# A change to a kernel

A Trainium2 kernel in Tile for eight cores. Each change is traced through the code before it is run; then its result is given, and at the end why.

## The reference

~~~python
import math
import jax, jax.numpy as jnp
from jax import lax
import numpy as np
D_MODEL = 1024
BATCH = 1
SEQ = 256
DEPTH = 2
N_SELF = DEPTH // 2
N_CROSS = DEPTH - N_SELF
N_DENSE = (DEPTH + 1) // 2
N_MOE = DEPTH // 2
CONV_WIDTH = 3
N_HEADS = 16
HEAD_DIM = D_MODEL // N_HEADS
BLOCK_Q = 128
D_FF = 2816
D_FF_EXPERT = 2816
N_EXPERTS = 8
TOP_K = 2
RMS_EPS = 1e-6
kernel_name = "yoco_shortconv_stickbreaking_moe"
def rms_norm(x, g):
    xf = x.astype(jnp.float32)
    y = xf * lax.rsqrt(jnp.mean(xf * xf, axis=-1, keepdims=True) + RMS_EPS)
    return (y * g.astype(jnp.float32)).astype(x.dtype)
def swiglu(h, w_gu, w_down):
    gate, up = jnp.split(h @ w_gu, 2, axis=-1)
    return (jax.nn.silu(gate) * up) @ w_down
def short_conv_mixer(h, w_in, conv_w, w_out):
    c_gate, val, b_gate = jnp.split(h @ w_in, 3, axis=-1)
    u = c_gate * val
    conv = lax.conv_general_dilated(
        u, conv_w[:, None, :].astype(u.dtype), window_strides=(1,),
        padding=[(CONV_WIDTH - 1, 0)], dimension_numbers=('NWC', 'WIO', 'NWC'),
        feature_group_count=D_MODEL)
    return (b_gate * conv) @ w_out
def stick_breaking_attention(q, k, v):
    seq = q.shape[1]
    scale = 1.0 / math.sqrt(HEAD_DIM)
    outs = []
    for blk in range(seq // BLOCK_Q):
        t0 = blk * BLOCK_Q
        t1 = t0 + BLOCK_Q
        qb = q[:, t0:t1].astype(jnp.float32)
        kb = k[:, :t1].astype(jnp.float32)
        vb = v[:, :t1]
        z = jnp.einsum('bqhd,bshd->bhqs', qb, kb) * scale
        t_idx = t0 + jnp.arange(BLOCK_Q)[:, None]
        s_idx = jnp.arange(t1)[None, :]
        causal = s_idx < t_idx
        log_1m_beta = jnp.where(causal, jax.nn.log_sigmoid(-z), 0.0)
        suffix = lax.cumsum(log_1m_beta, axis=3, reverse=True) - log_1m_beta
        attn = jnp.where(causal, jnp.exp(jax.nn.log_sigmoid(z) + suffix), 0.0)
        outs.append(jnp.einsum('bhqs,bshd->bqhd', attn.astype(vb.dtype), vb))
    return jnp.concatenate(outs, axis=1)
def moe_swiglu(h, w_router, w_gu, w_down):
    logits = (h @ w_router).astype(jnp.float32)
    top_val, top_idx = lax.top_k(logits, TOP_K)
    top_w = jax.nn.softmax(top_val, axis=-1)
    gates = jnp.sum(jax.nn.one_hot(top_idx, N_EXPERTS, dtype=jnp.float32) * top_w[..., None], axis=1)
    y = jnp.zeros_like(h)
    for e in range(N_EXPERTS):
        y = y + gates[:, e:e + 1].astype(h.dtype) * swiglu(h, w_gu[e], w_down[e])
    return y
def setup_float32(seed: int = 0) -> dict:
    key = jax.random.key(0)
    ks = jax.random.split(key, 16)
    f32 = jnp.float32
    d = D_MODEL
    def nrm(k, shape, fan_in):
        return jax.random.normal(k, shape, f32) * (fan_in ** -0.5)
    def gain(k, shape):
        return 1.0 + 0.02 * jax.random.normal(k, shape, f32)
    return {
        "x": jax.random.normal(ks[0], (BATCH, SEQ, d), f32),
        "g_mix": gain(ks[1], (DEPTH, d)),
        "g_ffn": gain(ks[2], (DEPTH, d)),
        "g_final": gain(ks[3], (d,)),
        "a_w_in": nrm(ks[4], (N_SELF, d, 3 * d), d),
        "a_conv_w": nrm(ks[5], (N_SELF, CONV_WIDTH, d), CONV_WIDTH),
        "a_w_out": nrm(ks[6], (N_SELF, d, d), d),
        "g_kv": gain(ks[7], (d,)),
        "w_kv": nrm(ks[8], (d, 2 * d), d),
        "b_w_q": nrm(ks[9], (N_CROSS, d, d), d),
        "b_w_o": nrm(ks[10], (N_CROSS, d, d), d),
        "ffn_w_gu": nrm(ks[11], (N_DENSE, d, 2 * D_FF), d),
        "ffn_w_down": nrm(ks[12], (N_DENSE, D_FF, d), D_FF),
        "moe_w_router": nrm(ks[13], (N_MOE, d, N_EXPERTS), d),
        "moe_w_gu": nrm(ks[14], (N_MOE, N_EXPERTS, d, 2 * D_FF_EXPERT), d),
        "moe_w_down": nrm(ks[15], (N_MOE, N_EXPERTS, D_FF_EXPERT, d), D_FF_EXPERT),
    }
def reference_float32(x, g_mix, g_ffn, g_final, a_w_in, a_conv_w, a_w_out, g_kv, w_kv,
              b_w_q, b_w_o, ffn_w_gu, ffn_w_down, moe_w_router, moe_w_gu, moe_w_down):
    bsz, seq, d = x.shape
    k_shared = None
    v_shared = None
    for i in range(DEPTH):
        if i < N_SELF:
            h = rms_norm(x, g_mix[i])
            x = x + short_conv_mixer(h, a_w_in[i], a_conv_w[i], a_w_out[i])
        else:
            if i == N_SELF:
                kv = rms_norm(x, g_kv) @ w_kv
                k_shared, v_shared = jnp.split(kv, 2, axis=-1)
                k_shared = k_shared.reshape(bsz, seq, N_HEADS, HEAD_DIM)
                v_shared = v_shared.reshape(bsz, seq, N_HEADS, HEAD_DIM)
            j = i - N_SELF
            h = rms_norm(x, g_mix[i])
            q = (h @ b_w_q[j]).reshape(bsz, seq, N_HEADS, HEAD_DIM)
            o = stick_breaking_attention(q, k_shared, v_shared).reshape(bsz, seq, d)
            x = x + o @ b_w_o[j]
        h = rms_norm(x, g_ffn[i])
        if i % 2 == 0:
            x = x + swiglu(h, ffn_w_gu[i // 2], ffn_w_down[i // 2])
        else:
            m = i // 2
            y = moe_swiglu(h.reshape(bsz * seq, d), moe_w_router[m], moe_w_gu[m], moe_w_down[m])
            x = x + y.reshape(bsz, seq, d)
    return rms_norm(x, g_final)
_drawn_inputs = setup_float32
def setup_float32(seed=0):
    import zlib
    import numpy as np
    out = dict(_drawn_inputs(seed))
    spreads = {}
    factors = {}
    for name, (base, spread) in spreads.items():
        noise = np.random.default_rng([zlib.crc32(name.encode()), seed]).standard_normal(out[name].shape)
        drawn = base * np.exp(spread * noise) if base else spread * noise
        out[name] = __import__('jax').numpy.asarray(drawn.astype(out[name].dtype))
    for name, factor in factors.items():
        out[name] = (out[name] * factor).astype(out[name].dtype)
    return out
def setup_inputs():
    return {k: jnp.asarray(v).astype(jnp.bfloat16) for k, v in setup_float32(0).items()}
def reference(**inputs):
    out = reference_float32(**{k: v.astype(jnp.float32) for k, v in inputs.items()})
    return jax.tree.map(lambda v: v.astype(jnp.bfloat16), out)
~~~

## The kernel

This version passes the check below. Parts that the changes do not touch are left out, as marked.

~~~python
import numpy as np
import concourse.bass as bass
from concourse import mybir
F32 = mybir.dt.float32
BF = mybir.dt.bfloat16
U32 = mybir.dt.uint32
AF = mybir.ActivationFunctionType
ALU = mybir.AluOpType
AX = mybir.AxisListType
CORES = ("core_a", "core_b", "hbm")
G = [list(range(8))]
NEG = -1.0e30
DEPTH = 4
LNEXP = "natural_log_exp_and_others"
def input_shard_spec():
    return {
        "a_w_out": (None, None, CORES),
        "a_conv_w": (None, None, CORES),
        "b_w_q": (None, None, CORES),
        "b_w_o": (None, None, CORES),
        "ffn_w_down": (None, CORES, None),
        "moe_w_router": (None, CORES, None),
        "moe_w_gu": (None, CORES, None, None),
        "moe_w_down": (None, CORES, None, None),
        "g_ffn": (None, CORES),
    }
def kernel(tc, ins, outs):
# ... lines 28 to 36 left out
    eid = nc.inline_tensor(
        np.repeat(np.arange(8, dtype=np.float32)[:, None], 128, 1)[:, :, None].copy(), "eid"
    )
    with (
        tc.sbuf_pool(name="w", bufs=1) as wp,
        tc.sbuf_pool(name="a", bufs=1) as ap,
        tc.sbuf_pool(name="rot", bufs=2) as rp,
        tc.psum_pool(name="ps", bufs=5) as pp,
        tc.psum_pool(name="ps2", bufs=1) as pq,
    ):
        keep = tc.keep_in_program_order
        def table(name):
            tc.keep_in_program_order(nc.scalar.preload_act_table_set(name))
        pid = nc.sync.partition_id()
        def psum(name):
            return pp.tile([128, 512], F32, name=name, tag="mm")
        def aux(name):
            return pq.tile([128, 512], F32, name=name, tag="aux", bufs=2)
        stream = []
        def wload(dst, src):
            d = nc.sync.dma_start(out=dst, in_=src)
            if len(stream) >= DEPTH:
                tc.add_manual_dep(d.ins, stream[-DEPTH].ins.name, sync_dep, reason="pace")
            stream.append(d)
            return d
        x = ins["x"][0]
        xt = ap.tile([128, 2, 1024], BF, name="xt", tag="xt")
        nc.sync.dma_start(out=xt[:, 0, :], in_=x[0:128, :])
        nc.scalar.dma_start(out=xt[:, 1, :], in_=x[128:256, :])
        gst = ap.tile([24, 128], BF, name="gst")
# ... lines 67 to 69 left out
        onesb = ap.tile([128, 128], BF, name="onesb")
        nc.vector.memset(onesb[:], 1.0)
        ones512 = onesb[:].unsqueeze(1).broadcast_to([128, 4, 128])
        def warm(n):
            d = pq.tile([128, 512], F32, name="warm", tag="warm")
            for _ in range(n):
                tc.keep_in_program_order(
                    nc.tensor.matmul(d[:].rearrange("p (a b) -> p a b", a=4), onesb[:], ones512, start=True, stop=True)
                )
        warm(9)
        win = wp.tile([128, 8, 3, 128], BF, name="win")
# ... lines 81 to 85 left out
        gst2 = ap.tile([5, 128], BF, name="gst2")
        nc.sync.dma_start(out=gst2[0:3, :], in_=ins["a_conv_w"][0])
        nc.sync.dma_start(out=gst2[3:5, :], in_=ins["g_ffn"][:, :])
        xs = ap.tile([128, 2, 128], BF, name="xs")
# ... lines 90 to 93 left out
        wout = wp.tile([128, 8, 128], BF, name="wout")
# ... lines 95 to 97 left out
        wfg = wp.tile([128, 8, 2, 352], BF, name="wfg")
# ... lines 99 to 103 left out
        wfd = wp.tile([128, 3, 1024], BF, name="wfd")
# ... lines 105 to 107 left out
        wkv = wp.tile([128, 8, 2, 128], BF, name="wkv")
        ksrc = ins["w_kv"].rearrange("(k p) (t c) -> p k t c", p=128, t=2)
        wq = wp.tile([128, 8, 128], BF, name="wq")
        qsrc = ins["b_w_q"][0].rearrange("(k p) c -> p k c", p=128)
        wo = wp.tile([128, 8, 128], BF, name="wo")
# ... lines 113 to 121 left out
        wr = ap.tile([128, 8], BF, name="wr")
        nc.sync.dma_start(out=wr[:], in_=ins["moe_w_router"][0])
        gfs = ap.tile([128, 128], BF, name="gfs")
# ... lines 125 to 128 left out
        gf1 = ap.tile([128, 128], BF, name="gf1")
        wload(gf1[:], ins["g_ffn"][1:2, :].broadcast_to([128, 128]))
        ecol = ap.tile([128, 1], F32, name="ecol")
        nc.sync.dma_start(out=ecol[:], in_=eid[bass.ds(pid, 1)].rearrange("o p f -> (o p) f"))
        sel = ap.tile([72, 9], F32, name="sel")
        nc.sync.dma_start(out=sel[:], in_=seld[:, :])
        sel_l = sel[:]
        mgu = wp.tile([128, 8, 5632], BF, name="mgu")
# ... lines 137 to 147 left out
        ):
            k0 = 0
            for tag, n in parts:
                if (g, tag) == (3, "wfd"):
                    off = 6
                else:
                    off = 0
                    t = wp.tile([128, 12 if tag == "wfd" else n, 256], BF, name="mdn_" + tag, tag=tag)
# ... lines 156 to 167 left out
        def tri(name, dt, fill, keep, base, cm, step, op):
            t = ap.tile([128, 128], dt, name=name)
            nc.gpsimd.memset(t[:], keep)
            nc.gpsimd.affine_select(
                out=t[:], in_=t[:], compare_op=op, fill=fill, base=base, pattern=[[step, 128]], channel_multiplier=cm
            )
            return t
        identb = tri("identb", BF, 0.0, 1.0, 0, 1, -1, ALU.is_equal)
        identf = tri("identf", F32, 0.0, 1.0, 0, 1, -1, ALU.is_equal)
        onesf = ap.tile([128, 128], F32, name="onesf")
        nc.vector.memset(onesf[:], 1.0)
        nones = ap.tile([128, 128], BF, name="nones")
        nc.vector.memset(nones[:], -1.0)
        mean8 = ap.tile([8, 128], F32, name="mean8")
        nc.vector.memset(mean8[:], 1.0 / 1024)
        ntri = tri("ntri", BF, 0.0, -1.0, 0, 1, -1, ALU.is_ge)
        mask = tri("mask", BF, 0.0, NEG, 0, 1, -1, ALU.is_ge)
        utri = tri("utri", BF, 0.0, 1.0, 0, -1, 1, ALU.is_gt)
        iot = ap.tile([128, 256], BF, name="iot")
        nc.gpsimd.iota(iot[:], pattern=[[1, 256]], base=0, channel_multiplier=0, allow_small_or_imprecise_dtypes=True)
        eps = ap.tile([128, 1], F32, name="eps")
        nc.vector.memset(eps[:], 1e-6)
        def rstd_of(dst, mean):
            nc.scalar.activation(dst, mean, AF.Ln, bias=eps[: dst.shape[0], :])
            nc.scalar.activation(dst, dst, AF.Exp, scale=-0.5)
        ssq0 = ap.tile([128, 2], F32, name="ssq0")
        junk = ap.tile([128, 1024], BF, name="junk", tag="ys")
        hT = ap.tile([128, 8, 256], BF, name="hT", tag="b4")
        tps = []
        for j in range(2):
            tp = pp.tile([128, 8, 128], BF, name="tp", tag="mm")
# ... lines 199 to 201 left out
        gps = pq.tile([128, 1024], BF, name="gps", tag="aux", bufs=2)
        nc.tensor.transpose(gps[:, 0:24], gst[:], identb[0:24, 0:24])
        warm(4)
        gv = ap.tile([128, 24], F32, name="gv")
        nc.vector.tensor_copy(gv[:], gps[:, 0:24])
        for kh in range(2):
            ks = slice(kh * 4, kh * 4 + 4)
            for j in range(2):
                nc.vector.tensor_tensor(
                    hT[:, ks, j * 128 : (j + 1) * 128],
                    tps[j][:, ks, :],
                    gv[:, ks].unsqueeze(2).broadcast_to([128, 4, 128]),
                    ALU.mult,
                )
        for j in range(2):
            nc.scalar.activation(junk[:], xt[:, j, :], AF.Square, accum_out=ssq0[:, j : j + 1])
        rs0 = ap.tile([128, 2], F32, name="rs0")
        nc.vector.tensor_scalar_mul(ssq0[:], ssq0[:], 1.0 / 1024)
        rstd_of(rs0[:], ssq0[:])
        dg = ap.tile([128, 2, 128], F32, name="dg", tag="dg")
        for j in range(2):
            nc.scalar.mul(dg[:, j, :], identf[:], rs0[:, j : j + 1])
        pin = []
        for t in range(3):
# ... lines 226 to 229 left out
            if t == 0:
# ... lines 231 to 234 left out
                gps2 = pq.tile([128, 1024], BF, name="gps2", tag="aux", bufs=2)
                nc.tensor.transpose(gps2[:, 0:5], gst2[:], identb[0:5, 0:5])
                gv2 = ap.tile([128, 5], F32, name="gv2")
                nc.scalar.copy(gv2[:], gps2[:, 0:5])
        rbq = ap.tile([128, 256], F32, name="rbq", tag="g1", bufs=2)
        nc.scalar.activation(rbq[:], psb[:, 0:256], AF.Square)
        rb0 = ap.tile([128, 256], F32, name="rb0", tag="rb", bufs=2)
        nc.scalar.copy(rb0[:], psb[:, 0:256])
        t1 = ap.tile([128, 256], F32, name="t1", tag="g1", bufs=2)
        u = ap.tile([128, 258], F32, name="u")
# ... lines 245 to 247 left out
        cv = ap.tile([128, 256], F32, name="cv", tag="u1", bufs=2)
        nc.vector.tensor_scalar_mul(cv[:], u[:, 2:258], gv2[:, 2:3])
        nc.vector.scalar_tensor_tensor(cv[:], u[:, 1:257], gv2[:, 1:2], cv[:], ALU.mult, ALU.add)
        nc.vector.scalar_tensor_tensor(cv[:], u[:, 0:256], gv2[:, 0:1], cv[:], ALU.mult, ALU.add)
        t3 = ap.tile([128, 256], F32, name="t3", tag="sg", bufs=2)
        nc.vector.tensor_mul(t3[:], pin[2][:, 0:256], rb0[:])
        ym = ap.tile([128, 256], BF, name="ym", tag="mine", bufs=2)
        nc.vector.tensor_mul(ym[:], cv[:], t3[:])
        def exchange(mine, stat=None, rows=0, a2a=False, shape=(8, 256), dt=BF, nwarm=8):
            dst = rp.tile([128, *shape], dt, name="recv", tag="recv")
            bufs = [dst[:]]
            st = None
            if stat is not None:
                st = rp.tile([72, 256], F32, name="strecv", tag="strecv")[0 : 8 * rows, :]
                bufs.append(st)
            with tc.collective(replica_groups=G, shared_outs=bufs, sems=len(bufs)) as cc:
                kw = dict(rearrange="R p S f -> S p R f") if a2a else dict(repeat="R p f -> S p R f")
                cc.remote_dma_broadcast_einops(dst[:], mine, remote_sem=cc.sems[0], **kw)
                if stat is not None:
                    cc.remote_dma_broadcast_einops(st, stat, remote_sem=cc.sems[1], repeat="R p f -> S (R p) f")
                if nwarm:
                    warm(nwarm)
                for s, b in zip(cc.sems, bufs):
                    cc.wait_inc(s, 16, acquire=[b])
            return dst, st
        def stat_row(name, xT):
            sq = ap.tile([128, 256], BF, name="sq", tag="sq")
            nc.scalar.activation(sq[:], xT, AF.Square)
            p = aux("pst")
            nc.tensor.matmul(p[0:1, 0:256], onesb[:, 0:1], sq[:], start=True, stop=True)
            st = ap.tile([9, 256], F32, name=name, tag="st", bufs=2)[0:1, :]
            nc.scalar.copy(st, p[0:1, 0:256])
            return st
        def bcast_rstd(name, lhsT, st):
            p = aux("pbc")
            nc.tensor.matmul(p[:, 0:256], lhsT, st, start=True, stop=True)
            rb = ap.tile([128, 256], F32, name=name, tag="rb", bufs=2)
            rstd_of(rb[:], p[:, 0:256])
            return rb
        yall, _ = exchange(ym[:], nwarm=14)
        xres = ap.tile([128, 256], F32, name="xres", tag="xres")
        xg = ap.tile([128, 256], F32, name="xg", tag="xg")
        txs = pq.tile([128, 1024], BF, name="txs", tag="aux", bufs=2)
        for j in range(2):
            nc.tensor.transpose(txs[:, j * 128 : (j + 1) * 128], xs[:, j, :], identb[:])
        nc.scalar.copy(xres[:], txs[:, 0:256])
        nc.scalar.mul(xg[:], txs[:, 0:256], gv2[:, 3:4])
# ... lines 295 to 297 left out
        x1g = ap.tile([128, 256], BF, name="x1g", tag="mine", bufs=2)
        nc.vector.scalar_tensor_tensor(x1g[:], p[:, 0:256], gv2[:, 3:4], xg[:], ALU.mult, ALU.add)
        x1T = ap.tile([128, 256], F32, name="x1T", tag="xT", bufs=2)
        nc.vector.tensor_add(x1T[:], p[:, 0:256], xres[:])
        st1 = stat_row("st1", x1T[:])
        h1, s1 = exchange(x1g[:], st1, 1, nwarm=6)
        aT = ap.tile([128, 3, 256], BF, name="aT", tag="aT")
        for m in range(3):
            c0, c1 = m * 128, min(352, m * 128 + 128)
            w = c1 - c0
            pg = psum("pg")
            for k in range(8):
                nc.tensor.matmul(pg[:w, 0:256], wfg[:, k, 0, c0:c1], h1[:, k, :], start=(k == 0), stop=(k == 7))
            if m == 0:
                rb1 = bcast_rstd("rb1", mean8[:], s1)
                table("silu_and_others")
            pu = psum("pu")
            for k in range(8):
                nc.tensor.matmul(pu[:w, 0:256], wfg[:, k, 1, c0:c1], h1[:, k, :], start=(k == 0), stop=(k == 7))
            g1 = ap.tile([128, 256], F32, name="g1", tag="g1", bufs=2)
            sg = ap.tile([128, 256], F32, name="sg", tag="sg", bufs=2)
            u1 = ap.tile([128, 256], F32, name="u1", tag="u1", bufs=2)
# ... lines 320 to 323 left out
        dpart = ap.tile([128, 8, 256], BF, name="dpart", tag="b4")
        for m2 in range(4):
# ... lines 326 to 338 left out
            if m2 % 2 == 0:
                nc.vector.tensor_copy(dst, p[:])
            else:
                nc.scalar.copy(dst, p[:])
        table(LNEXP)
        dall, _ = exchange(dpart[:], a2a=True, nwarm=9)
        for k in range(8):
            keep(nc.vector.tensor_scalar_mul(wkv[:, k], wkv[:, k], gv[:, 16 + k : 17 + k]))
            keep(nc.scalar.mul(wq[:, k], wq[:, k], gv[:, 8 + k : 9 + k]))
        p = psum("px2")
        for k in range(8):
            nc.tensor.matmul(p[:, 0:256], identb[:], dall[:, k, :], start=(k == 0), stop=(k == 7))
        x2b = ap.tile([128, 256], BF, name="x2b", tag="mine", bufs=2)
        nc.vector.tensor_add(x2b[:], p[:, 0:256], x1T[:])
        x2T = ap.tile([128, 256], F32, name="x2T", tag="xT", bufs=2)
        nc.vector.tensor_add(x2T[:], p[:, 0:256], x1T[:])
        st2 = stat_row("st2", x2T[:])
        h2, s2 = exchange(x2b[:], st2, 1, nwarm=6)
        x2g = ap.tile([128, 256], F32, name="x2g", tag="xg")
        nc.vector.tensor_scalar_mul(x2g[:], x2T[:], gv2[:, 4:5])
        x2t = ap.tile([128, 256], F32, name="x2t", tag="xres")
        ptt = aux("ptt")
# ... lines 361 to 363 left out
        pk = psum("pk")
        for k in range(8):
            nc.tensor.matmul(pk[:, 0:256], wkv[:, k, 0, :], h2[:, k, :], start=(k == 0), stop=(k == 7))
        rb2 = bcast_rstd("rb2", mean8[:], s2)
        pqr = psum("pqr")
        for k in range(8):
            nc.tensor.matmul(pqr[:, 0:256], wq[:, k, :], h2[:, k, :], start=(k == 0), stop=(k == 7))
        ptk = aux("ptk")
        for j in range(2):
            nc.tensor.matmul(
                ptk[:, j : j + 1], s2[:, j * 128 : (j + 1) * 128], mean8[:, 0:1], start=True, stop=True
            )
        rt2 = ap.tile([128, 2], F32, name="rt2")
        rstd_of(rt2[:], ptk[:, 0:2])
        kT = ap.tile([128, 256], BF, name="kT")
        qT = ap.tile([128, 256], BF, name="qT")
        vv = ap.tile([128, 2, 128], BF, name="vv")
        nc.vector.tensor_mul(kT[:], pk[:, 0:256], rb2[:])
        nc.vector.scalar_tensor_tensor(qT[:], pqr[:, 0:256], 0.125, rb2[:], ALU.mult, ALU.mult)
        za, zb = [], []
        for h in range(2):
            sl = slice(h * 64, h * 64 + 64)
            z0 = psum("z0")
            z1 = psum("z1")
            nc.tensor.matmul(z0[:, 0:256], kT[sl, 0:128], qT[sl, :], start=True, stop=False)
            nc.tensor.matmul(z0[:, 0:128], identb[:], mask[:], start=False, stop=True)
            nc.tensor.matmul(z1[:, 0:128], kT[sl, 128:256], qT[sl, 128:256], start=True, stop=False)
            nc.tensor.matmul(z1[:, 0:128], identb[:], mask[:], start=False, stop=True)
            za.append(z0)
            zb.append(z1)
        pv = psum("pv")
        for j in range(2):
            for k in range(8):
# ... lines 397 to 403 left out
        warm(4)
        sps = []
        for h in range(2):
            ab = ap.tile([128, 384], F32, name="ab", tag="ab", bufs=2)
            nc.scalar.activation(ab[:, 0:256], za[h][:, 0:256], AF.Abs)
            nc.scalar.activation(ab[:, 256:384], zb[h][:, 0:128], AF.Abs)
            nc.scalar.activation(ab[:], ab[:], AF.Exp, scale=-1.0)
            nc.scalar.activation(ab[:], ab[:], AF.Ln, bias=1.0)
            sp = ap.tile([128, 384], BF, name="sp", tag="sp", bufs=2)
            nc.vector.scalar_tensor_tensor(sp[:, 0:256], za[h][:, 0:256], 0.0, ab[:, 0:256], ALU.max, ALU.add)
            nc.vector.scalar_tensor_tensor(sp[:, 256:384], zb[h][:, 0:128], 0.0, ab[:, 256:384], ALU.max, ALU.add)
            sps.append(sp)
        for j in range(2):
            nc.vector.tensor_scalar_mul(vv[:, j, :], pv[:, j * 128 : (j + 1) * 128], rt2[:, j : j + 1])
        po = aux("poh")
        omine = ap.tile([128, 256], BF, name="omine", tag="mine", bufs=2)
        for h in range(2):
            sl = slice(h * 64, h * 64 + 64)
            sp = sps[h]
            nc.tensor.matmul(
                za[h][:, 0:256], ntri[:], sp[:, 0:256], start=False, stop=True, skip_group_check=True
            )
            nc.tensor.matmul(
                za[h][:, 128:256], nones[:], sp[:, 256:384], start=False, stop=True, skip_group_check=True
            )
            nc.tensor.matmul(
                zb[h][:, 0:128], ntri[:], sp[:, 256:384], start=False, stop=True, skip_group_check=True
            )
            at = ap.tile([128, 384], BF, name="at", tag="at", bufs=2)
            nc.scalar.activation(at[:, 0:256], za[h][:, 0:256], AF.Exp)
            nc.scalar.activation(at[:, 256:384], zb[h][:, 0:128], AF.Exp)
            nc.tensor.matmul(po[sl, 0:256], vv[:, 0, sl], at[:, 0:256], start=True, stop=False)
            nc.tensor.matmul(po[sl, 128:256], vv[:, 1, sl], at[:, 256:384], start=False, stop=True)
        nc.vector.tensor_copy(omine[:], po[:, 0:256])
        oall, _ = exchange(omine[:], nwarm=9)
        wl = ap.tile([128, 9], F32, name="wl")
        nc.vector.memset(wl[:], 0.0)
        keep(nc.vector.tensor_copy(wl[:, 0:8], wr[:]))
        on9 = ap.tile([128, 9], BF, name="on9")
        nc.vector.memset(on9[:], 0.0)
        nc.vector.memset(on9[:, 8:9], 1.0)
        p = psum("pwo")
        for k in range(8):
            nc.tensor.matmul(p[:, 0:256], wo[:, k, :], oall[:, k, :], start=(k == 0), stop=(k == 7))
# ... lines 448 to 457 left out
        x3T = ap.tile([128, 256], F32, name="x3T", tag="sg", bufs=2)
        nc.vector.tensor_add(x3T[:], p[:, 0:256], x2T[:])
        sq3 = ap.tile([128, 256], BF, name="sq3", tag="sq")
        nc.scalar.activation(sq3[:], x3T[:], AF.Square)
        x3f = ap.tile([128, 256], F32, name="x3f", tag="g1", bufs=2)
        nc.vector.scalar_tensor_tensor(x3f[:], p[:, 0:256], gv2[:, 4:5], x2g[:], ALU.mult, ALU.add)
        x3t = ap.tile([128, 256], F32, name="x3t")
        nc.vector.tensor_add(x3t[:], pt[:, 0:256], x2t[:])
        x3g = ap.tile([128, 2, 128], BF, name="x3g", tag="mine", bufs=2)
        nc.vector.tensor_tensor(
            x3g[:],
            x3t[:].rearrange("p (j d) -> p j d", j=2),
            gf1[:].unsqueeze(1).broadcast_to([128, 2, 128]),
            ALU.mult,
        )
        pl = aux("pl")
        nc.tensor.matmul(pl[0:9, 0:256], wl[:], x3f[:], start=True, stop=False)
        nc.tensor.matmul(pl[0:9, 0:256], on9[:], sq3[:], start=False, stop=True)
        st3 = ap.tile([9, 256], F32, name="st3", tag="st", bufs=2)
        nc.scalar.copy(st3[:], pl[0:9, 0:256])
        h3, s3 = exchange(x3g[:].rearrange("p j d -> p (j d)"), st3[:], 9, nwarm=6)
        lg = ap.tile([128, 2, 9], F32, name="lg")
# ... lines 480 to 486 left out
        rt3 = ap.tile([128, 2], F32, name="rt3")
        rstd_of(rt3[:], lg[:, :, 8])
        m8 = ap.tile([128, 2, 8], F32, name="m8")
        i8 = ap.tile([128, 2, 8], U32, name="i8")
# ... lines 491 to 493 left out
        eq = ap.tile([128, 2, 2], F32, name="eq")
        nc.vector.tensor_scalar(eq[:], i8[:, :, 0:2], ecol[:], None, ALU.is_equal)
        selb = ap.tile([128, 2], BF, name="selb")
# ... lines 497 to 504 left out
        cnti = ap.tile([1, 2], mybir.dt.int32, name="cnti")
# ... lines 506 to 515 left out
        def dcopy(i, out, in_):
            d = nc.vector.tensor_copy(out.shape_from_register(srd[i]), in_.shape_from_register(srd[i]))
            tc.add_manual_dep(d.ins, msd.ins.name, nosync, reason="shape")
        def dact(out, in_, func):
            d = nc.scalar.activation(out.shape_from_register(sra), in_.shape_from_register(sra), func)
            tc.add_manual_dep(d.ins, msa.ins.name, nosync, reason="shape")
        def dmm(i, out, lhsT, rhs, **kw):
            d = nc.tensor.matmul(out.shape_from_register(sr[i]), lhsT, rhs.shape_from_register(sr[i]), **kw)
            tc.add_manual_dep(d.ins, ms[i].ins.name, nosync, reason="shape")
        pen = ap.tile([128, 2], F32, name="pen")
        nc.vector.tensor_scalar(pen[:], selb[:], -4096.0, 4096.0, ALU.mult, ALU.add)
        pos = ap.tile([128, 2], F32, name="pos")
        nc.vector.tensor_add(pos[:], ppos[:, 0:2], pen[:])
        Pm = ap.tile([128, 2, 256], BF, name="Pm", tag="ab", bufs=2)
# ... lines 530 to 533 left out
        dd = ap.tile([128, 2], F32, name="dd")
        nc.vector.tensor_sub(dd[:], m8[:, :, 1], m8[:, :, 0])
        nc.vector.tensor_mul(dd[:], dd[:], rt3[:])
        ex = ap.tile([128, 2], F32, name="ex")
        nc.scalar.activation(ex[:], dd[:], AF.Exp)
        table("silu_and_others")
        w1 = ap.tile([128, 2], F32, name="w1")
        nc.vector.tensor_scalar_add(w1[:], ex[:], 1.0)
        nc.vector.reciprocal(w1[:], w1[:])
        w2 = ap.tile([128, 2], F32, name="w2")
        nc.vector.tensor_mul(w2[:], ex[:], w1[:])
        gate = ap.tile([128, 2], F32, name="gate")
# ... lines 546 to 548 left out
        hs = ap.tile([128, 8, 256], BF, name="hs", tag="xt")
# ... lines 550 to 566 left out
        PG = ap.tile([128, 2, 256], BF, name="PG", tag="ab", bufs=2)
# ... lines 568 to 571 left out
        ea = wp.tile([128, 22, 256], BF, name="ea", tag="wfg")
        sgs, ups = [], []
        for i in range(2):
            sgs.append(ap.tile([128, 512], BF, name="sgm", tag="sg", bufs=2))
            ups.append(ap.tile([128, 512], BF, name="upm", tag="g1", bufs=2))
# ... lines 577 to 597 left out
        pgT = pq.tile([128, 1024], BF, name="pgT", tag="aux", bufs=2)
# ... lines 599 to 603 left out
        PGT = ap.tile([128, 2, 256], BF, name="PGT")
        nc.vector.tensor_copy(PGT[:].rearrange("p a b -> p (a b)"), pgT[:, 0:512])
        table(LNEXP)
        yT = ap.tile([128, 8, 256], BF, name="yT", tag="b4")
        keep(nc.gpsimd.memset(yT[:], 0.0))
        py = {}
        def down(db, k0, k1):
            if k0 == 0:
                py[db] = psum("py")
            for k in range(k0, k1):
                dmm(
                    0,
                    py[db][:, 0:256],
                    mdn[db // 2, k][:, (db % 2) * 128 : (db % 2) * 128 + 128],
                    ea[:, k, :],
                    start=(k == 0),
                    stop=(k == 21),
                )
            if k1 == 22:
                dcopy(0, yT[:, db, :], py[db][:, 0:256])
        ys = ap.tile([128, 2, 1024], BF, name="ys", tag="ys")
        big = ap.tile([1, 1], F32, name="big")
# ... lines 626 to 629 left out
        def turn(n):
            tp = pq.tile([128, 2, 4, 128], BF, name="tpy", tag="aux", bufs=2)
            for i in range(4):
                for h in range(2):
                    nc.tensor.transpose(tp[:, h, i, :], yT[:, n * 4 + i, h * 128 : (h + 1) * 128], identb[:])
            nc.vector.tensor_copy(ys[:, 0, n * 512 : n * 512 + 512], tp[:, 0].rearrange("p a b -> p (a b)"))
            nc.scalar.copy(ys[:, 1, n * 512 : n * 512 + 512], tp[:, 1].rearrange("p a b -> p (a b)"))
        for db in range(3):
            down(db, 0, 20)
        for db in range(3):
            down(db, 20, 22)
        for db in range(3, 6):
            down(db, 0, 22)
        turn(0)
        for db in range(6, 8):
            down(db, 0, 22)
        turn(1)
        yp = ap.tile([128, 8, 2, 128], BF, name="yp", tag="xt")
        for n in range(2):
            for j in range(2):
                p = psum("pc")
                nc.tensor.matmul(
                    p[:], PGT[:, 0, j * 128 : (j + 1) * 128], ys[:, 0, n * 512 : n * 512 + 512], start=True, stop=False
                )
                dmm(
# ... lines 655 to 663 left out
                if j == 0:
                    nc.vector.tensor_copy(dst, src)
                else:
                    nc.scalar.copy(dst, src)
        yr, _ = exchange(yp[:].rearrange("p s j d -> p s (j d)"), a2a=True)
        p = psum("px4")
        for k in range(8):
            nc.tensor.matmul(p[:, 0:256], identb[:], yr[:, k, :], start=(k == 0), stop=(k == 7))
        x4 = ap.tile([128, 256], F32, name="x4", tag="u1", bufs=2)
        nc.vector.tensor_add(x4[:], p[:, 0:256], x3t[:])
        pay = ap.tile([128, 130], F32, name="pay")
# ... lines 675 to 680 left out
        for j in range(2):
            sqj = ap.tile([128, 128], F32, name="sqj", tag="sqj", bufs=2)
            nc.scalar.activation(
                sqj[:], x4[:, j * 128 : (j + 1) * 128], AF.Square, accum_out=pay[:, 128 + j : 129 + j]
            )
        fin, _ = exchange(pay[:], shape=(8, 130), dt=F32, nwarm=0)
        sf = ap.tile([128, 2], F32, name="sf")
        nc.vector.tensor_reduce(sf[:], fin[:, :, 128:130].rearrange("p r j -> p j r"), AX.X, ALU.add)
        rf = ap.tile([128, 2], F32, name="rf")
        nc.vector.tensor_scalar_mul(sf[:], sf[:], 1.0 / 1024)
        rstd_of(rf[:], sf[:])
        ot2 = ap.tile([128, 2, 8, 128], BF, name="ot2", tag="b4")
        for j in range(2):
            ot = ot2[:, j]
            src = fin[:, :, j * 64 : (j + 1) * 64].bitcast(BF)
            if j == 0:
                nc.vector.tensor_scalar_mul(ot, src, rf[:, 0:1])
            else:
                nc.scalar.mul(ot, src, rf[:, 1:2])
            (nc.scalar if j else nc.sync).dma_start(out=out[0, j * 128 : (j + 1) * 128, :], in_=ot.rearrange("p r d -> p (r d)"))
~~~

## The check

Each version is built for the chip and then run in the instruction-level simulator with its race detector on. The run must end, and the outputs must be finite and agree with the reference within bounds. A version can fail by a data race, a semaphore race, a deadlock, NaN or inf, wrong values, a read of memory that it has not written, or a refusal by the build. The simulator fills memory that was never written with NaN and refuses most reads of bytes that still belong to an earlier tile. Tile gives a tile its slot at its first write; tiles of one tag take their slots in the order in which the code first writes them, while other ready work may be reordered; a deadlock over slots is found when the kernel is built. The race detector takes semaphore waits and drains, with what follows from them, as order. Queue order serves between TensorE's matmuls and transposes, except in the row-tile case below; on another engine it does not order a compute instruction's write after an earlier compute instruction's read, whatever the distance. It also counts as data races, when nothing orders them, two engines on one PSUM bank and 32-partition quadrant, reads included; two matmuls from different row tiles of one tiling mode into one bank and quadrant; and two Pool instructions in which different Q7 cores both read or both write the same 16 partitions, the cores being counted from each operand's start partition. A wait on an engine's compute instruction covers its earlier compute instructions. Most reads of SBUF or PSUM bytes last written under another tensor's name are refused, padding included.

## Change 1, to the kernel above

~~~diff
--- before.py
+++ after.py
@@ -1,3 +1,5 @@
+import math
+from contextlib import ExitStack
 import numpy as np
 import concourse.bass as bass
 from concourse import mybir
@@ -11,6 +13,7 @@
 G = [list(range(8))]
 NEG = -1.0e30
 DEPTH = 4
+SPC = 16.0
 LNEXP = "natural_log_exp_and_others"
 def input_shard_spec():
     return {
@@ -40,14 +43,22 @@
     with (
         tc.sbuf_pool(name="w", bufs=1) as wp,
         tc.sbuf_pool(name="a", bufs=1) as ap,
-        tc.sbuf_pool(name="rot", bufs=2) as rp,
         tc.psum_pool(name="ps", bufs=5) as pp,
         tc.psum_pool(name="ps2", bufs=1) as pq,
+        ExitStack() as es,
     ):
         keep = tc.keep_in_program_order
         def table(name):
             tc.keep_in_program_order(nc.scalar.preload_act_table_set(name))
         pid = nc.sync.partition_id()
+        bufs = [ap.tile([128, 8, 256], BF, name="recv%d" % i) for i in range(2)]
+        strecv = ap.tile([72, 256], F32, name="strecv")
+        fin = ap.tile([128, 8, 130], F32, name="fin")
+        cc = es.enter_context(
+            tc.collective(replica_groups=G, shared_outs=[bufs[0][:], bufs[1][:], strecv[:], fin[:]], sems=11)
+        )
+        free_sems = list(cc.sems)
+        hops = []
         def psum(name):
             return pp.tile([128, 512], F32, name=name, tag="mm")
         def aux(name):
@@ -185,6 +196,8 @@
         utri = tri("utri", BF, 0.0, 1.0, 0, -1, 1, ALU.is_gt)
         iot = ap.tile([128, 256], BF, name="iot")
         nc.gpsimd.iota(iot[:], pattern=[[1, 256]], base=0, channel_multiplier=0, allow_small_or_imprecise_dtypes=True)
+        spb = ap.tile([128, 1], F32, name="spb")
+        nc.vector.memset(spb[:], math.exp(-SPC))
         eps = ap.tile([128, 1], F32, name="eps")
         nc.vector.memset(eps[:], 1e-6)
         def rstd_of(dst, mean):
@@ -207,12 +220,16 @@
         for kh in range(2):
             ks = slice(kh * 4, kh * 4 + 4)
             for j in range(2):
-                nc.vector.tensor_tensor(
-                    hT[:, ks, j * 128 : (j + 1) * 128],
-                    tps[j][:, ks, :],
-                    gv[:, ks].unsqueeze(2).broadcast_to([128, 4, 128]),
-                    ALU.mult,
-                )
+                if (kh, j) == (1, 1):
+                    for k in range(4, 8):
+                        nc.scalar.mul(hT[:, k, 128:256], tps[1][:, k, :], gv[:, k : k + 1])
+                else:
+                    nc.vector.tensor_tensor(
+                        hT[:, ks, j * 128 : (j + 1) * 128],
+                        tps[j][:, ks, :],
+                        gv[:, ks].unsqueeze(2).broadcast_to([128, 4, 128]),
+                        ALU.mult,
+                    )
         for j in range(2):
             nc.scalar.activation(junk[:], xt[:, j, :], AF.Square, accum_out=ssq0[:, j : j + 1])
         rs0 = ap.tile([128, 2], F32, name="rs0")
@@ -253,23 +270,22 @@
         nc.vector.tensor_mul(t3[:], pin[2][:, 0:256], rb0[:])
         ym = ap.tile([128, 256], BF, name="ym", tag="mine", bufs=2)
         nc.vector.tensor_mul(ym[:], cv[:], t3[:])
-        def exchange(mine, stat=None, rows=0, a2a=False, shape=(8, 256), dt=BF, nwarm=8):
-            dst = rp.tile([128, *shape], dt, name="recv", tag="recv")
-            bufs = [dst[:]]
-            st = None
-            if stat is not None:
-                st = rp.tile([72, 256], F32, name="strecv", tag="strecv")[0 : 8 * rows, :]
-                bufs.append(st)
-            with tc.collective(replica_groups=G, shared_outs=bufs, sems=len(bufs)) as cc:
-                kw = dict(rearrange="R p S f -> S p R f") if a2a else dict(repeat="R p f -> S p R f")
-                cc.remote_dma_broadcast_einops(dst[:], mine, remote_sem=cc.sems[0], **kw)
-                if stat is not None:
-                    cc.remote_dma_broadcast_einops(st, stat, remote_sem=cc.sems[1], repeat="R p f -> S (R p) f")
-                if nwarm:
-                    warm(nwarm)
-                for s, b in zip(cc.sems, bufs):
-                    cc.wait_inc(s, 16, acquire=[b])
-            return dst, st
+        def send(dst, mine, rows=None, a2a=False):
+            sem = free_sems.pop(0)
+            if a2a:
+                kw = dict(rearrange="R p S f -> S p R f")
+            elif rows:
+                kw = dict(repeat="R p f -> S (R p) f")
+            else:
+                kw = dict(repeat="R p f -> S p R f")
+            cc.remote_dma_broadcast_einops(dst, mine, remote_sem=sem, **kw)
+            return sem, dst
+        def land(*sent):
+            for sem, dst in sent:
+                cc.wait_inc(sem, 16, acquire=[dst])
+        def recv():
+            hops.append(0)
+            return bufs[len(hops) % 2]
         def stat_row(name, xT):
             sq = ap.tile([128, 256], BF, name="sq", tag="sq")
             nc.scalar.activation(sq[:], xT, AF.Square)
@@ -284,7 +300,10 @@
             rb = ap.tile([128, 256], F32, name=name, tag="rb", bufs=2)
             rstd_of(rb[:], p[:, 0:256])
             return rb
-        yall, _ = exchange(ym[:], nwarm=14)
+        yall = recv()
+        sent = send(yall[:], ym[:])
+        warm(14)
+        land(sent)
         xres = ap.tile([128, 256], F32, name="xres", tag="xres")
         xg = ap.tile([128, 256], F32, name="xg", tag="xg")
         txs = pq.tile([128, 1024], BF, name="txs", tag="aux", bufs=2)
@@ -299,8 +318,15 @@
         nc.vector.scalar_tensor_tensor(x1g[:], p[:, 0:256], gv2[:, 3:4], xg[:], ALU.mult, ALU.add)
         x1T = ap.tile([128, 256], F32, name="x1T", tag="xT", bufs=2)
         nc.vector.tensor_add(x1T[:], p[:, 0:256], xres[:])
+        h1, s1 = recv(), strecv[0:8, :]
+        sent = send(h1[:], x1g[:])
+        warm(3)
         st1 = stat_row("st1", x1T[:])
-        h1, s1 = exchange(x1g[:], st1, 1, nwarm=6)
+        sent_st = send(s1, st1, 1)
+        warm(6)
+        land(sent, sent_st)
+        rb1 = bcast_rstd("rb1", mean8[:], s1)
+        table("silu_and_others")
         aT = ap.tile([128, 3, 256], BF, name="aT", tag="aT")
         for m in range(3):
             c0, c1 = m * 128, min(352, m * 128 + 128)
@@ -308,9 +334,6 @@
             pg = psum("pg")
             for k in range(8):
                 nc.tensor.matmul(pg[:w, 0:256], wfg[:, k, 0, c0:c1], h1[:, k, :], start=(k == 0), stop=(k == 7))
-            if m == 0:
-                rb1 = bcast_rstd("rb1", mean8[:], s1)
-                table("silu_and_others")
             pu = psum("pu")
             for k in range(8):
                 nc.tensor.matmul(pu[:w, 0:256], wfg[:, k, 1, c0:c1], h1[:, k, :], start=(k == 0), stop=(k == 7))
@@ -341,10 +364,13 @@
             else:
                 nc.scalar.copy(dst, p[:])
         table(LNEXP)
-        dall, _ = exchange(dpart[:], a2a=True, nwarm=9)
+        dall = recv()
+        sent = send(dall[:], dpart[:], a2a=True)
+        warm(9)
         for k in range(8):
             keep(nc.vector.tensor_scalar_mul(wkv[:, k], wkv[:, k], gv[:, 16 + k : 17 + k]))
             keep(nc.scalar.mul(wq[:, k], wq[:, k], gv[:, 8 + k : 9 + k]))
+        land(sent)
         p = psum("px2")
         for k in range(8):
             nc.tensor.matmul(p[:, 0:256], identb[:], dall[:, k, :], start=(k == 0), stop=(k == 7))
@@ -352,8 +378,11 @@
         nc.vector.tensor_add(x2b[:], p[:, 0:256], x1T[:])
         x2T = ap.tile([128, 256], F32, name="x2T", tag="xT", bufs=2)
         nc.vector.tensor_add(x2T[:], p[:, 0:256], x1T[:])
+        h2, s2 = recv(), strecv[0:8, :]
+        sent = send(h2[:], x2b[:])
+        warm(3)
         st2 = stat_row("st2", x2T[:])
-        h2, s2 = exchange(x2b[:], st2, 1, nwarm=6)
+        sent_st = send(s2, st2, 1)
         x2g = ap.tile([128, 256], F32, name="x2g", tag="xg")
         nc.vector.tensor_scalar_mul(x2g[:], x2T[:], gv2[:, 4:5])
         x2t = ap.tile([128, 256], F32, name="x2t", tag="xres")
@@ -361,36 +390,24 @@
         for j in range(2):
             nc.tensor.transpose(ptt[:, j * 128 : (j + 1) * 128], x2T[:, j * 128 : (j + 1) * 128], identf[:])
         nc.vector.tensor_copy(x2t[:], ptt[:, 0:256])
+        warm(6)
+        land(sent, sent_st)
+        rb2 = bcast_rstd("rb2", mean8[:], s2)
         pk = psum("pk")
         for k in range(8):
             nc.tensor.matmul(pk[:, 0:256], wkv[:, k, 0, :], h2[:, k, :], start=(k == 0), stop=(k == 7))
-        rb2 = bcast_rstd("rb2", mean8[:], s2)
+        kT = ap.tile([128, 256], BF, name="kT")
+        nc.vector.tensor_mul(kT[:], pk[:, 0:256], rb2[:])
         pqr = psum("pqr")
         for k in range(8):
             nc.tensor.matmul(pqr[:, 0:256], wq[:, k, :], h2[:, k, :], start=(k == 0), stop=(k == 7))
+        qT = ap.tile([128, 256], BF, name="qT")
+        nc.vector.scalar_tensor_tensor(qT[:], pqr[:, 0:256], 0.125, rb2[:], ALU.mult, ALU.mult)
         ptk = aux("ptk")
         for j in range(2):
             nc.tensor.matmul(
                 ptk[:, j : j + 1], s2[:, j * 128 : (j + 1) * 128], mean8[:, 0:1], start=True, stop=True
             )
-        rt2 = ap.tile([128, 2], F32, name="rt2")
-        rstd_of(rt2[:], ptk[:, 0:2])
-        kT = ap.tile([128, 256], BF, name="kT")
-        qT = ap.tile([128, 256], BF, name="qT")
-        vv = ap.tile([128, 2, 128], BF, name="vv")
-        nc.vector.tensor_mul(kT[:], pk[:, 0:256], rb2[:])
-        nc.vector.scalar_tensor_tensor(qT[:], pqr[:, 0:256], 0.125, rb2[:], ALU.mult, ALU.mult)
-        za, zb = [], []
-        for h in range(2):
-            sl = slice(h * 64, h * 64 + 64)
-            z0 = psum("z0")
-            z1 = psum("z1")
-            nc.tensor.matmul(z0[:, 0:256], kT[sl, 0:128], qT[sl, :], start=True, stop=False)
-            nc.tensor.matmul(z0[:, 0:128], identb[:], mask[:], start=False, stop=True)
-            nc.tensor.matmul(z1[:, 0:128], kT[sl, 128:256], qT[sl, 128:256], start=True, stop=False)
-            nc.tensor.matmul(z1[:, 0:128], identb[:], mask[:], start=False, stop=True)
-            za.append(z0)
-            zb.append(z1)
         pv = psum("pv")
         for j in range(2):
             for k in range(8):
@@ -401,18 +418,30 @@
                     start=(k == 0),
                     stop=(k == 7),
                 )
-        warm(4)
+        za = []
+        for h in range(2):
+            sl = slice(h * 64, h * 64 + 64)
+            z = psum("z")
+            nc.tensor.matmul(z[:, 0:256], kT[sl, 0:128], qT[sl, :], start=True, stop=False)
+            nc.tensor.matmul(z[:, 0:128], identb[:], mask[:], start=False, stop=True)
+            nc.tensor.matmul(z[:, 256:384], kT[sl, 128:256], qT[sl, 128:256], start=True, stop=False)
+            nc.tensor.matmul(z[:, 256:384], identb[:], mask[:], start=False, stop=True)
+            za.append(z)
+        warm(5)
         sps = []
         for h in range(2):
             ab = ap.tile([128, 384], F32, name="ab", tag="ab", bufs=2)
-            nc.scalar.activation(ab[:, 0:256], za[h][:, 0:256], AF.Abs)
-            nc.scalar.activation(ab[:, 256:384], zb[h][:, 0:128], AF.Abs)
-            nc.scalar.activation(ab[:], ab[:], AF.Exp, scale=-1.0)
-            nc.scalar.activation(ab[:], ab[:], AF.Ln, bias=1.0)
+            nc.vector.tensor_scalar_min(ab[:], za[h][:, 0:384], SPC)
+            nc.scalar.activation(ab[:], ab[:], AF.Exp)
+            nc.scalar.activation(ab[:], ab[:], AF.Ln, scale=math.exp(-SPC), bias=spb[:])
+            sps.append(ab)
+        rt2 = ap.tile([128, 2], F32, name="rt2")
+        rstd_of(rt2[:], ptk[:, 0:2])
+        for h in range(2):
             sp = ap.tile([128, 384], BF, name="sp", tag="sp", bufs=2)
-            nc.vector.scalar_tensor_tensor(sp[:, 0:256], za[h][:, 0:256], 0.0, ab[:, 0:256], ALU.max, ALU.add)
-            nc.vector.scalar_tensor_tensor(sp[:, 256:384], zb[h][:, 0:128], 0.0, ab[:, 256:384], ALU.max, ALU.add)
-            sps.append(sp)
+            nc.vector.scalar_tensor_tensor(sp[:], za[h][:, 0:384], SPC, sps[h][:], ALU.max, ALU.add)
+            sps[h] = sp
+        vv = ap.tile([128, 2, 128], BF, name="vv")
         for j in range(2):
             nc.vector.tensor_scalar_mul(vv[:, j, :], pv[:, j * 128 : (j + 1) * 128], rt2[:, j : j + 1])
         po = aux("poh")
@@ -420,25 +449,21 @@
         for h in range(2):
             sl = slice(h * 64, h * 64 + 64)
             sp = sps[h]
-            nc.tensor.matmul(
-                za[h][:, 0:256], ntri[:], sp[:, 0:256], start=False, stop=True, skip_group_check=True
-            )
-            nc.tensor.matmul(
-                za[h][:, 128:256], nones[:], sp[:, 256:384], start=False, stop=True, skip_group_check=True
-            )
-            nc.tensor.matmul(
-                zb[h][:, 0:128], ntri[:], sp[:, 256:384], start=False, stop=True, skip_group_check=True
-            )
+            z = za[h]
+            nc.tensor.matmul(z[:, 0:256], ntri[:], sp[:, 0:256], start=False, stop=True, skip_group_check=True)
+            nc.tensor.matmul(z[:, 128:256], nones[:], sp[:, 256:384], start=False, stop=True, skip_group_check=True)
+            nc.tensor.matmul(z[:, 256:384], ntri[:], sp[:, 256:384], start=False, stop=True, skip_group_check=True)
             at = ap.tile([128, 384], BF, name="at", tag="at", bufs=2)
-            nc.scalar.activation(at[:, 0:256], za[h][:, 0:256], AF.Exp)
-            nc.scalar.activation(at[:, 256:384], zb[h][:, 0:128], AF.Exp)
+            nc.scalar.activation(at[:], z[:, 0:384], AF.Exp)
             nc.tensor.matmul(po[sl, 0:256], vv[:, 0, sl], at[:, 0:256], start=True, stop=False)
             nc.tensor.matmul(po[sl, 128:256], vv[:, 1, sl], at[:, 256:384], start=False, stop=True)
         nc.vector.tensor_copy(omine[:], po[:, 0:256])
-        oall, _ = exchange(omine[:], nwarm=9)
+        oall = recv()
+        sent = send(oall[:], omine[:])
+        warm(9)
+        land(sent)
         wl = ap.tile([128, 9], F32, name="wl")
         nc.vector.memset(wl[:], 0.0)
-        keep(nc.vector.tensor_copy(wl[:, 0:8], wr[:]))
         on9 = ap.tile([128, 9], BF, name="on9")
         nc.vector.memset(on9[:], 0.0)
         nc.vector.memset(on9[:, 8:9], 1.0)
@@ -457,10 +482,10 @@
                 )
         x3T = ap.tile([128, 256], F32, name="x3T", tag="sg", bufs=2)
         nc.vector.tensor_add(x3T[:], p[:, 0:256], x2T[:])
+        x3f = ap.tile([128, 256], F32, name="x3f", tag="g1", bufs=2)
+        nc.vector.scalar_tensor_tensor(x3f[:], p[:, 0:256], gv2[:, 4:5], x2g[:], ALU.mult, ALU.add)
         sq3 = ap.tile([128, 256], BF, name="sq3", tag="sq")
         nc.scalar.activation(sq3[:], x3T[:], AF.Square)
-        x3f = ap.tile([128, 256], F32, name="x3f", tag="g1", bufs=2)
-        nc.vector.scalar_tensor_tensor(x3f[:], p[:, 0:256], gv2[:, 4:5], x2g[:], ALU.mult, ALU.add)
         x3t = ap.tile([128, 256], F32, name="x3t")
         nc.vector.tensor_add(x3t[:], pt[:, 0:256], x2t[:])
         x3g = ap.tile([128, 2, 128], BF, name="x3g", tag="mine", bufs=2)
@@ -470,12 +495,17 @@
             gf1[:].unsqueeze(1).broadcast_to([128, 2, 128]),
             ALU.mult,
         )
+        keep(nc.vector.tensor_copy(wl[:, 0:8], wr[:]))
         pl = aux("pl")
         nc.tensor.matmul(pl[0:9, 0:256], wl[:], x3f[:], start=True, stop=False)
         nc.tensor.matmul(pl[0:9, 0:256], on9[:], sq3[:], start=False, stop=True)
         st3 = ap.tile([9, 256], F32, name="st3", tag="st", bufs=2)
         nc.scalar.copy(st3[:], pl[0:9, 0:256])
-        h3, s3 = exchange(x3g[:].rearrange("p j d -> p (j d)"), st3[:], 9, nwarm=6)
+        h3, s3 = recv(), strecv[:]
+        sent_st = send(s3, st3[:], 9)
+        sent = send(h3[:], x3g[:].rearrange("p j d -> p (j d)"))
+        warm(7)
+        land(sent_st, sent)
         lg = ap.tile([128, 2, 9], F32, name="lg")
         pr = aux("pr")
         for j in range(2):
@@ -634,18 +664,8 @@
                     nc.tensor.transpose(tp[:, h, i, :], yT[:, n * 4 + i, h * 128 : (h + 1) * 128], identb[:])
             nc.vector.tensor_copy(ys[:, 0, n * 512 : n * 512 + 512], tp[:, 0].rearrange("p a b -> p (a b)"))
             nc.scalar.copy(ys[:, 1, n * 512 : n * 512 + 512], tp[:, 1].rearrange("p a b -> p (a b)"))
-        for db in range(3):
-            down(db, 0, 20)
-        for db in range(3):
-            down(db, 20, 22)
-        for db in range(3, 6):
-            down(db, 0, 22)
-        turn(0)
-        for db in range(6, 8):
-            down(db, 0, 22)
-        turn(1)
         yp = ap.tile([128, 8, 2, 128], BF, name="yp", tag="xt")
-        for n in range(2):
+        def combine(n):
             for j in range(2):
                 p = psum("pc")
                 nc.tensor.matmul(
@@ -665,7 +685,23 @@
                     nc.vector.tensor_copy(dst, src)
                 else:
                     nc.scalar.copy(dst, src)
-        yr, _ = exchange(yp[:].rearrange("p s j d -> p s (j d)"), a2a=True)
+        for db in range(3):
+            down(db, 0, 20)
+        for db in range(3):
+            down(db, 20, 22)
+        for db in range(3, 5):
+            down(db, 0, 22)
+        turn(0)
+        for db in range(5, 7):
+            down(db, 0, 22)
+        combine(0)
+        down(7, 0, 22)
+        turn(1)
+        combine(1)
+        yr = recv()
+        sent = send(yr[:], yp[:].rearrange("p s j d -> p s (j d)"), a2a=True)
+        warm(14)
+        land(sent)
         p = psum("px4")
         for k in range(8):
             nc.tensor.matmul(p[:, 0:256], identb[:], yr[:, k, :], start=(k == 0), stop=(k == 7))
@@ -683,7 +719,7 @@
             nc.scalar.activation(
                 sqj[:], x4[:, j * 128 : (j + 1) * 128], AF.Square, accum_out=pay[:, 128 + j : 129 + j]
             )
-        fin, _ = exchange(pay[:], shape=(8, 130), dt=F32, nwarm=0)
+        land(send(fin[:], pay[:]))
         sf = ap.tile([128, 2], F32, name="sf")
         nc.vector.tensor_reduce(sf[:], fin[:, :, 128:130].rearrange("p r j -> p j r"), AX.X, ALU.add)
         rf = ap.tile([128, 2], F32, name="rf")
@@ -693,8 +729,5 @@
         for j in range(2):
             ot = ot2[:, j]
             src = fin[:, :, j * 64 : (j + 1) * 64].bitcast(BF)
-            if j == 0:
-                nc.vector.tensor_scalar_mul(ot, src, rf[:, 0:1])
-            else:
-                nc.scalar.mul(ot, src, rf[:, 1:2])
+            nc.vector.tensor_scalar_mul(ot, src, rf[:, j : j + 1])
             (nc.scalar if j else nc.sync).dma_start(out=out[0, j * 128 : (j + 1) * 128, :], in_=ot.rearrange("p r d -> p (r d)"))
~~~

### Trace

1. The hunks, in order.
   - Imports and `SPC`; pool `rot` is removed. `bufs[0]`, `bufs[1]`, `strecv` and `fin` become fixed tiles of pool `a`, under one collective with `sems=11`.
   - `spb` is added, filled with exp(-16).
   - A quarter of the `hT` scaling moves from Vector to Scalar.
   - `exchange` is split into `send`, `land` and `recv`.
   - Hops 1 to 5 are rewritten. The h1 and h2 payloads leave before their statistics, and `rb1`/`rb2` come earlier.
   - Attention: `z0` and `z1` of a head merge into one PSUM tile `z`, columns 0:256 and 256:384. Softplus is rewritten.
   - The `wl` copy moves, and `x3f` moves above `sq3`.
   - h3 sends its statistics first.
   - The down loop interleaves `turn` and `combine`. The last hop uses `fin`, and both output halves go to Vector.

2. Semaphore count. The sends are yall 1, h1 2, dall 1, h2 2, oall 1, h3 2, yr 1, fin 1, which is 11. `free_sems.pop(0)` empties the list exactly, and no semaphore serves two sends. `land` waits 16 on each, as the removed `cc.wait_inc(s, 16, acquire=[b])` did. Every removed wait has a counterpart: `land(sent)`, `land(sent, sent_st)`, `land(sent_st, sent)`, `land(send(fin[:], pay[:]))`.

3. Buffer reuse across cores. `recv` appends, then takes `len(hops) % 2`: yall→1, h1→0, dall→1, h2→0, oall→1, h3→0, yr→1. Can a fast core write `dall` into a peer's `bufs[1]` while the peer still reads `yall`? The sender's `dpart` needs `h1` from every core. Each core's `x1g` needs the PSUM result that contracts `yall` (the matmul lines are left out, its use `p[:, 0:256]` is printed). So that read is over first. For `h2` over `h1`, `dall` must have landed, and every `dpart` comes after the sender's reads of `h1`. The chain closes for the middle trip too: `h3` overwrites `h2` only after `oall`, whose `omine` needs `kT`, `qT` and `vv`.

4. `strecv` has one slot where there were two. `s2` may overwrite `s1` only after `dall` landed; `dpart` follows `aT`, which follows `rb1`, the reader of `s1`. `s3` may overwrite `s2` only after `oall`; `omine` needs `vv`, hence `rt2`, hence `ptk`, the last reader of `s2`. `fin` is written once. The rows read are those that landed: 0:8 for the first two, all 72 for the third.

5. Space. The old pool held 2 × 4160 bytes for `recv` and 2 × 1024 for `strecv`, 10368. The new tiles take 2 × 4096 + 1024 + 4160 = 13376, plus a few bytes for `spb`. Growth is about 3 KiB per partition; the total cannot be formed because several tiles are in left-out lines.

6. `hT` on Scalar: `tps[1]` is 8 × 128 × 2 = 2048 bytes, one bank, read by Vector for k 0..3 and by Scalar for k 4..7. Two engines reading one bank would collide if unordered; the PSUM page of the Trainium skill counts read against read. Both reads go through the one tile, whose same-bank accesses by two engines are serialized, so this access is ordered.

7. PSUM slots. Tag `mm` has five: `pk`, `pqr`, `pv`, `z`, `z` are at most five live at once, fewer than before. Tag `aux` has two: `pst`, `ptt`, `pbc`, `ptk`, `poh` alternate. `ptk` is held until `rt2`, while `poh` takes the slot freed by `rb2`. No slot cycle appears.

8. Softplus. `ab = min(z, 16)`, then exp, then `Ln(e^-16 * e^ab + e^-16)` = softplus(min(z,16)) - 16. Then `max(z, 16) + ab` gives softplus(z) for z below 16, and about z above. For a masked z of -1e30, exp gives 0, Ln gives -16, and the sum is 0 up to rounding near 16. No infinity arises, and `spb[:]` is written by the memset before use.

9. The merged `z`. Shape [128, 512] F32 is 2048 bytes, exactly one bank. Written bits for h = 0:
   - `matmul(z[:, 0:256], kT..., start=True, stop=False)`: the bank's bits are cleared, then set on columns 0..255, data S.
   - `matmul(z[:, 0:128], identb, mask, start=False)`: the bits are set, so the mask adds.
   - `matmul(z[:, 256:384], kT..., start=True, stop=False)`: what does this clear? The Trainium skill's PSUM page states that a first matmul clears the bits of the whole 2 KiB bank, on each 32-partition quadrant the output touches, whichever columns it writes. The output spans 128 partitions, hence all four quadrants. Columns 0..255 keep their data but lose their bits; 256..383 are set.
   - `matmul(z[:, 256:384], identb, mask, start=False)`: adds correctly.

   At this point the data is right, so `ab` and `sp` are right for all 384 columns.

10. The second use of the bank. `matmul(z[:, 0:256], ntri[:], sp[:, 0:256], start=False, ..., skip_group_check=True)` is meant to add the negative suffix sums to S plus mask. The bits of 0..255 are clear, so it overwrites and sets them. Does any line set those bits between? Only Vector touches the tile between (`tensor_scalar_min`, `scalar_tensor_tensor`), as a reader, and it does not change the bits. The `warm(5)` matmuls go to another bank. So the scores and the -1e30 mask are lost in columns 0..255. `nones` on 128:256 then adds, and `ntri` on 256:384 adds properly.

11. Consequence. `at[:, 0:256] = exp(z)` becomes exp(-suffix sum). For s ≥ t in the diagonal block, the `sp` terms are masked to about 0, so the weight is about exp(0) = 1 where it should be 0. Query t = 0 should receive zero and instead sums all 128 rows of `vv`. Values stay finite, since exponents are at or below about 0. h = 1 repeats this in its own bank. In the old code `z1` was another tile in another bank, so its `start=True` could not reach `z0`; the merge removed that protection.

12. The error enters `omine`, `oall`, `x3T` and the routing of every core; at the first 128 queries future rows with weight 1 swamp the true sums. It cannot hide under rounding.

13. Remaining places. `wl` has its memset before the moved copy, and the `pl` matmul after it. `turn(0)` needs `yT` 0..3, done after db 4; `combine(0)` needs `ys` columns 0..511 from `turn(0)`; `turn(1)` follows `down(7)`. `yp` takes tag `xt` after `hs`, in the same order of first writes. Part of `combine` is left out, but the diff moves it whole.

14. Weighing. Semaphores, buffer reuse and slots close. The second `start=True` in one bank, followed by an accumulation onto the earlier columns, is certain on every schedule that keeps the TensorE order. Whether a group check objects to it is not shown, as the page speaks of no error. The forecast is finite, wrong outputs.

Verdict before the run: it gives wrong values (chance of passing: 4 in 100).

### Result

The version gave wrong values.

~~~text
AssertionError: relative error 8.795215e-01 > 2e-2
assert 0.8795214715800167 < 0.02
~~~

## Trying a fix

Steps 9 and 10 found the fault behind relative error 8.795215e-01 against 2e-2. A repair must leave columns 0:256 of `z` with their bits set when `ntri` arrives: one start per bank, at its first matmul, and one accumulation group up to the last mask.

~~~diff
--- before.py
+++ after.py
@@ -424,6 +424,6 @@
             z = psum("z")
             nc.tensor.matmul(z[:, 0:256], kT[sl, 0:128], qT[sl, :], start=True, stop=False)
-            nc.tensor.matmul(z[:, 0:128], identb[:], mask[:], start=False, stop=True)
-            nc.tensor.matmul(z[:, 256:384], kT[sl, 128:256], qT[sl, 128:256], start=True, stop=False)
+            nc.tensor.matmul(z[:, 0:128], identb[:], mask[:], start=False, stop=False)
+            nc.tensor.matmul(z[:, 256:384], kT[sl, 128:256], qT[sl, 128:256], start=False, stop=False)
             nc.tensor.matmul(z[:, 256:384], identb[:], mask[:], start=False, stop=True)
             za.append(z)
~~~

The first start clears the whole bank, so the 256:384 score matmul finds clear bits and overwrites, and its mask then adds. Columns 0:256 keep their bits and `ntri` and `nones` accumulate. No tile, semaphore or instruction is added. The risks are a group check that objects to columns 256:384 opening without their own start, and a second error in the rewritten softplus that the large one hid; its arithmetic holds in float32. Chance of passing: 86 in 100.

The patched version passed the check.

The run confirms the patch as a whole: the check accepts columns 256:384 opened with `start=False`, and the outputs agree within 2e-2, so no second error in softplus shows. The change from `stop=True` to `stop=False` on the first mask was not tried alone; by the PSUM page of the Trainium skill the last-matmul flag changes nothing on trn2 hardware. Nor is one start per bank the only possible repair: two banks, as before the change, would keep the bits too. The patch cures the fault; it adds no order and gives up no part of the change. The patched version was not run on a chip.

## Why change 1 failed

The deciding rule is the PSUM page of the Trainium skill: `first_mm` clears the written bits over bank × quadrants, not over the columns written, and a matmul without it overwrites where the bit is clear. The page reports this clearing as measured on trn2 silicon, so by that page a chip would overwrite columns 0:256 of `z` too.

The trace in hindsight. Steps 9 and 10 decided it, and they hold. Recounted: 11 sends against `sems=11`; removed pool 2 × 4160 + 2 × 1024 = 10368 bytes, new tiles 2 × 4096 + 1024 + 4160 = 13376; 512 F32 columns fill one 2048-byte bank. Steps 3, 4 and 13 rest partly on left-out lines (the matmul that reads `yall`, the lines between `rb1` and `dpart`, part of `combine`). Step 14's doubt about a group check is settled: the failing version was built and ran to the comparison. The patched version leaves the semaphores, buffer parity, PSUM slots, softplus and `hT` split as they were and passed, which supports steps 2 to 8.

To carry over. When PSUM tiles are merged into one bank, look for every `start=True` into that bank and quadrant: a second one clears the bits of columns that a later `start=False` matmul still means to add to.
